# A change to a kernel

A Trainium2 kernel in raw Bass. Each change is traced through the code before it is run; then its result is given, and at the end why.

## The inputs

From the reference program:

~~~python
D_MODEL = 1024
BATCH = 1
SEQ = 256
DEPTH = 2
N_MIXERS = 2
SSM_EXPAND = 2
SSM_D_INNER = SSM_EXPAND * D_MODEL
SSM_HEADDIM = 64
SSM_N_HEADS = SSM_D_INNER // SSM_HEADDIM
SSM_N_GROUPS = 8
SSM_HEADS_PER_GROUP = SSM_N_HEADS // SSM_N_GROUPS
SSM_D_STATE = 128
SSM_CONV_K = 4
SSM_CHUNK = 128
SSM_CONV_DIM = SSM_D_INNER + 2 * SSM_N_GROUPS * SSM_D_STATE
SSM_IN_DIM = SSM_D_INNER + SSM_CONV_DIM + SSM_N_HEADS
ATTN_HEAD_DIM = 64
ATTN_N_HEADS = D_MODEL // (2 * ATTN_HEAD_DIM)
ATTN_V_DIM = 2 * ATTN_HEAD_DIM
ATTN_QKV_DIM = 3 * D_MODEL
ROT_DIM = ATTN_HEAD_DIM // 4
ROPE_THETA = 500000.0
Q_BLOCK = 128
MOE_GROUPS = 4
MOE_EXPERTS_PER_GROUP = 8
MOE_N_EXPERTS = MOE_GROUPS * MOE_EXPERTS_PER_GROUP
MOE_TOP_K = 2
MOE_D_FF = 512
MOE_BLOCK = 128
DEEPNORM_ALPHA = (2 * DEPTH) ** 0.25
DEEPNORM_BETA = (8 * DEPTH) ** -0.25
NORM_EPS = 1e-5
N_SSM_LAYERS = (DEPTH + N_MIXERS - 1) // N_MIXERS
N_ATTN_LAYERS = DEPTH // N_MIXERS
N_META = 16
EXPAND = 2
BLOCK = 128
def setup_inputs(seed=0):
    out = dict(first_inputs(seed))
    for name, value in second_inputs(seed + 1).items():
        if name != "x":
            out[name + "_2"] = value
    return out
def setup_inputs(seed=0):
    import zlib
    import numpy as np
    out = dict(_drawn_inputs(seed))
    spreads = {}
    factors = {'ssm_d': 5.437,
     'ssm_norm_w': 3.256,
     'attn_lam_k2': 3.53,
     'attn_subln_w': 5.825,
     'norm_g_2': 6.636,
     'mla_g_q_lat_2': 8.0,
     'mla_g_kv_lat_2': 8.0,
     'mla_g_qn_2': 8.0,
     'mla_g_kn_2': 8.0,
     'swa_g_qn_2': 8.0,
     'swa_g_kn_2': 8.0,
     'swa_sink_2': 8.0,
     'lru_b_a_2': 64.0,
     'lru_b_x_2': 63.924,
     'lru_conv_b_2': 8.0}
    for name, (base, spread) in spreads.items():
        noise = np.random.default_rng([zlib.crc32(name.encode()), seed]).standard_normal(out[name].shape)
        drawn = base * np.exp(spread * noise) if base else spread * noise
        out[name] = jnp.asarray(drawn.astype(out[name].dtype))
    for name, factor in factors.items():
        out[name] = (out[name] * factor).astype(out[name].dtype)
    return out
~~~

## The kernel

This version passes the check below. Parts that the changes do not touch are left out, as marked.

~~~python
import itertools
import math
from contextlib import ExitStack
import numpy as np
import concourse.bass as bass
from concourse import mybir
ALU = mybir.AluOpType
ACT = mybir.ActivationFunctionType
AXX = mybir.AxisListType.X
F32 = mybir.dt.float32
BF16 = mybir.dt.bfloat16
I32 = mybir.dt.int32
# ... lines 13 to 15 left out
FAST = 2
# ... lines 17 to 42 left out
class Sig:
    def __init__(self, sem, keys, after=None):
        self.sem, self.keys, self.raised, self.after = sem, list(keys), 0, after
        at = after.end if after else 0
        self.value = {k: at + i + 1 for i, k in enumerate(self.keys)}
        self.end = at + len(self.keys)
    def __call__(self, *key):
        return self.sem, self.value[key]
    def up(self, *key):
        assert self.keys[self.raised] == key, (self.keys[self.raised], key)
        assert not self.after or self.after.raised == len(self.after.keys)
        self.raised += 1
        return self.sem, 1
class Steps:
    def __init__(self, sem):
        self.sem, self.n = sem, 0
    def __call__(self):
        return self.sem, self.n
    def up(self):
        self.n += 1
        return self.sem, 1
# ... lines 64 to 69 left out
        before, self.gone[id(b)], self.at[key] = self.gone.get(id(b)), gone, b
# ... lines 71 to 85 left out
def each(*ranges):
    return list(itertools.product(*ranges))
# ... lines 88 to 92 left out
def area(t, at, shape):
    n = int(np.prod(shape))
    ap = t[:, at:at + n]
    if len(shape) == 2:
        ap = ap.rearrange("p (a b) -> p a b", a=shape[0])
    elif len(shape) == 3:
        ap = ap.rearrange("p (a b c) -> p a b c", a=shape[0], b=shape[1])
    elif len(shape) == 4:
        ap = ap.rearrange("p (a b c d) -> p a b c d", a=shape[0], b=shape[1], c=shape[2])
    return ap
# ... lines 103 to 111 left out
def build(nc, A, out):
    ctx = ExitStack()
    with ctx:
        def sb(name, shape, dt=F32):
            return ctx.enter_context(nc.sbuf_tensor(name, shape, dt))
        def sem(name):
            return ctx.enter_context(nc.semaphore(name))
        def sig(name, *ranges):
            return Sig(sem(name), each(*ranges))
        def then(before, *ranges):
            return Sig(before.sem, each(*ranges), before)
        ps = [ctx.enter_context(nc.psum_tensor(f"ps{i}", [128, 512], F32)) for i in range(8)]
        ring_t = sb("ring", [128, NSLOT, 4096])
# ... lines 125 to 139 left out
        xT, hm = xl[:, 0:3072].rearrange("p (k t) -> p k t", k=8), xl[:, 3072:4096]
# ... lines 141 to 167 left out
        vs, as_, gs = Steps(sem("dve_step")), Steps(sem("act_step")), Steps(sem("pool_step"))
        bc_in = sem("bc_in")
        NORMS = [(s, t) for s in ("m0", "f0", "m1", "f1") for t in range(2)]
        turned = Sig(sem("turned"), [(s, t, n) for s in ("m0", "f0", "m1") for t in range(2) for n in range(2)])
        xT_in = Sig(sem("xT_in"), turned.keys)
        ln_var, ln_rs = Sig(sem("ln_var"), NORMS), Sig(sem("ln_rs"), NORMS)
        ln_out = Sig(sem("ln_out"), [k + (i,) for k in NORMS for i in range(2)])
# ... lines 175 to 183 left out
        mm_seg, acT_in, dec_d = sig("mm_seg", range(2)), sig("acT_in", range(1)), sig("dec_d", G8, range(2))
# ... lines 185 to 188 left out
        mm_y, mm_off, yv_in, off_in = sig("mm_y", G8), sig("mm_off", G8), sig("yv_in", G8), sig("off_in", G8)
        gated, y_sq, y_var, y_rs = sig("gated", G8), sig("y_sq", G8), sig("y_var", G8), sig("y_rs", G8)
# ... lines 191 to 197 stand in the diff
        cnt_mm, flagged = sig("cnt_mm", L2), sig("flagged", L2)
        listed, tabled = sig("listed", L2, (-1, 0, 1) + tuple(range(2, NE // 2, 2))), then(acum_mm, L2)
        hb1_in, rest_in, hb2_in, hb3_in = (sig(n, L2) for n in ("hb1_in", "rest_in", "hb2_in", "hb3_in"))
        slot_mm, swt_in = sig("slot_mm", L2, P16), sig("swt_in", L2, P16)
        yh = Sig(sem("yh"), [(l, p, n) for l, p, n in each(L2, P16, range(2)) if n or p < NE // 2 - 1])
        gat_mm, xg0, xg1 = sig("gat_mm", L2, P16, range(2)), sig("xg0", L2, P16), sig("xg1", L2, P16)
        silu_in, hs_in = sig("silu_in", L2, P16), sig("hs_in", L2, P16)
        gate_mm = Sig(sem("gate_mm"), [(l, p, a) for l, p in each(L2, P16) for a in ((-1, 0, 1) if p == 1 else (0, 1))])
# ... lines 206 to 208 left out
        last_mm = Sig(sem("last_mm"), [(l, n, t) for l, t, n in each(L2, range(2), range(2))])
# ... lines 210 to 218 left out
        qkv_mm, qkv_in = Sig(sem("qkv_mm"), QKV), Sig(sem("qkv_in"), [(1, 2, 0), (1, 2, 1)])
        roped = Sig(sem("roped"), [(0, 0), (0, 1), ("t", 3), ("t", 4)] + LATER[0:4] + [(1, 0)] + LATER[4:8] + [(1, 1)])
# ... lines 221 to 235 stand in the diff
        ao_mm = sig("ao_mm", range(2), range(2), range(2))
        spl_abs, spl_ln = then(dt_abs, range(1)), then(dt_ln, range(1))
        ZR = [(0, 2), (0, 0), (0, 1), (1, 2), (1, 0), (1, 1)]
        z_sq, z_var, z_rs = Sig(y_sq.sem, ZR, y_sq), Sig(y_var.sem, ZR, y_var), Sig(sem("z_rs"), ZR)
        mz_in, mzT_in = then(ygT_in, range(1)), then(cs_in, range(1))
        mx_in = then(mzT_in, range(1))
        z_in = Sig(y_norm.sem, ZR[1:], y_norm)
        z_mm = Sig(tr_y.sem, [k + (n,) for k in ZR for n in range(2 if k[0] or k[1] < 2 else 1)], tr_y)
        zT_in = Sig(gated.sem, [k + (n,) for k in ZR[1:] for n in range(2)], gated)
        lat_mm = Sig(out_mm.sem, each((2, 0, 1), range(2)), out_mm)
# ... lines 246 to 251 left out
        lT_mm, lT_in = Sig(sem("lT_mm"), LT), Sig(sem("lT_in"), LT)
# ... lines 253 to 255 left out
        pq_mm, pk_mm = Sig(mm_y.sem, PQ, mm_y), Sig(mm_off.sem, [k for k in PQ if k[0] < 5], mm_off)
        pq_in = Sig(sem("pq_in"), [(u, t) for u in U8 for t in range(2 if u else 3)])
        pk_in = Sig(sem("pk_in"), [k for k in pq_in.keys if k[0] < 5])
        pq_m, pk_m, kp_u = then(dte_d, range(4, 8)), then(e_sub, (4,)), sig("kp_u", range(4))
        NR = [(0, 0), (1, 0)] + [x for u in range(1, 8) for x in ([(0, u), (1, u)] if u <= 4 else [(0, u)])]
        nr_sq, nr_var, nr_rs, nr_in = (Sig(sem(n), NR) for n in ("nr_sq", "nr_var", "nr_rs", "nr_in"))
        TU = [(i, u, j) for i, u in NR for j in range(3 if u < 4 else 2)]
        tu_mm, tu_in = Sig(sem("tu_mm"), TU), Sig(sem("tu_in"), TU)
        PAIRED = ((0, 0), (1, 0), (0, 1), (1, 1))
        es_mm = Sig(mm_seg.sem, [(u, *x) for u in range(4) for x in PAIRED + ((0, 2),)] + [
# ... lines 266 to 274 left out
        eo_mm = Sig(sem("eo_mm"), EO)
        eo_in = Sig(sem("eo_in"), [(0, 0), (0, 1), (0, 2), (1, 2), (1, 0), (1, 1)])
        oc_mm, og_mm, lr_mm = then(mm_conv, G8, range(2)), then(mm_z, G8, range(2)), then(tr_x, G8, G8)
        OUT = ((0, 0, 0, 512), (0, 1, 0, 512), (1, 0, 0, 512), (1, 1, 0, 256), (1, 1, 256, 256))
# ... lines 279 to 285 stand in the diff
        oo_in = Sig(yv_in.sem, [x[0:3] for x in OUT], yv_in)
        og_in, lr_in, lt_in = then(zs_in, G8, range(2)), then(mx_in, G8, G8), then(Bl_in, G8)
        la_in, rt_in = then(dec_e, G8), then(S0_in, G8)
        ix_in = Sig(y_rs.sem, [k for cb in G8 for k in ([("s", cb + 1)] if cb + 1 in HALVED else []) + [(cb,)]], y_rs)
        class Ring:
# ... lines 291 to 309 left out
            def before(self, *key):
                return self.chunks[key][2]
        ring = Ring()
# ... lines 313 to 323 left out
        for hf, n, last in WO:
# ... lines 325 to 366 left out
        for cb in range(8):
# ... lines 368 to 381 left out
        t1, t2 = m(2, 32), m(2, 32)
        ssq, rsg = m(4), m(4)
        wzdt = area(big, 0, (8, 288))
        def wo(hf, n):
            return kview(8, 512)(ring.view("wo", hf, n))
        def wflat(hf, n):
            return ring.view("wo", hf, n)[:, 0:3584]
        wsumv = ring.view("sum")[:, 0:3584]
# ... lines 390 to 403 left out
        zs, cv, cs = m(2, 2, 256), m(4, 256), m(2, 4, 256)
# ... lines 405 to 414 left out
        mx, mi, s4, mxg, shift = m(2, 8), m(2, 8), m(2, 8), m(2, 8), m(40)
# ... lines 416 to 462 left out
        s2 = [m(3, 2), m(3, 2)]
        mxn, sm, esk = [m(3), m(3)], [m(3), m(3)], m(3)
        spl, sp2, sp3 = m(32), m(32), m(32)
        zt = [area(work, 4608 + t * 1024, (1024,)) for t in range(3)]
        xTu = [area(work, 4608 + t * 1024, (8, 128)) for t in range(2)]
        zdiag = [area(work, 6656 + t * 128, (128,)) for t in range(2)]
        zjunk = [area(big, 1024 + i * 512, (512,)) for i in range(4)]
# ... lines 470 to 472 left out
        lat, junk = area(work, m.at, (3, 704)), area(work, m.at + 2112, (384,))
# ... lines 474 to 483 left out
        yT = area(big, 0, (16, 272))
        rt = lnb[:, :, :].rearrange("p a b -> p (a b)")
        squares = [sqb_q, area(rt, 576, (3, 2, 192))]
        cM, sM = area(rt, 0, (3, 32)), area(rt, 96, (3, 32))
        cS, sS = area(rt, 192, (3, 64)), area(rt, 384, (3, 64))
        m = Arena(work, 7680)
        xc, sgt = [m(2, 272), m(2, 272)], [m(2, 272), m(2, 272)]
        rr, tu, hf = [m(2, 2, 272), m(2, 2, 272)], m(2, 2, 272), m(2, 2, 272)
        m = Arena(tail, 8192)
        ii, aa, tt = ([m(2, 2, 272), m(2, 2, 272)] for _ in range(3))
        ysum2 = m(6, 128)
        wsum2 = [lnb[:, :, :].rearrange("p a n -> p (a n)"), area(work, 6528, (1024,))]
        gsums = [area(lnb[:, :, :].rearrange("p a n -> p (a n)"), 512 * i, (4, 128)) for i in range(4)]
        hsums = [area(big, 8 * 272 + 512 * i, (4, 128)) for i in range(4)]
# ... lines 498 to 501 left out
        def oo(hf, n):
            return kview(8, 512)(ring.view("oo", hf, n))
        def oflat(hf, n, c0=0, c1=3072):
            return ring.view("oo", hf, n)[:, c0:c1]
        def yo(t, hf):
            return yT[:, hf:12:2, 16 + t * 128:144 + t * 128]
# ... lines 508 to 514 left out
        oacc = {"p1": ps[2], "p6": ps[2], "p7": ps[2], "p5": ps[3], "c12": ps[3], "p3": ps[3],
                "p2": ps[7], "c11": ps[7], "c22": ps[5], "c21": ps[7], "p4": ps[7]}
        ab, eb, ob = Banks(ps), Banks(ps), Banks(ps)
# ... lines 518 to 525 left out
        def tensor_in(e, g, part):
            i = g % 2
# ... lines 528 to 534 stand in the diff
                lw = (wv[:, :, 256 + 128 * j:384 + 128 * j] if g else w0) if half == 0 else \
                    wb[:, :, 256 * j + 128 * i:256 * j + 128 * i + 128]
                if g == 0:
                    for ks in (range(4), range(4, 8)):
# ... lines 539 to 541 left out
                        elif j == 0:
# ... lines 543 to 560 left out
        def tensor_seven(e, g, half, j):
            x, y = ps[5], ps[2 + half]
            s1, s2, s4 = (wsums[half][:, i] for i in range(3))
            t1, t2, t3, t4 = xsums
            def product(b, at, w, x_):
                for k in range(4):
                    last = e.matmul(b[:, 128 * at:128 * at + 128], w[:, k, :], x_[:, k, :], start=k == 0, stop=k == 3)
# ... lines 568 to 574 stand in the diff
                product(x, 2, s2, t2).then_inc(*part_mm.up(g, half))
            else:
                e.wait_ge(*(cs_in(g - 1) if g > FAST else conv(g - 1, half)))
                product(y, 1, s1, t1)
                product(y, 2, wq(g, half, 1, 0), t3)
                product(y, 0, wq(g, half, 1, 1), t4)
                product(y, 3, s4, xq(1, 1)).then_inc(*mm_conv.up(g, half))
# ... lines 582 to 595 left out
        def tensor_scan(e, g, part):
            i = g % 2
            BT, CT = cs[:, i, 2, :], cs[:, i, 3, :]
# ... lines 599 to 631 left out
            elif part == 2:
# ... lines 633 to 649 left out
        def tensor_mix(e, name):
            lhs, rhs = {
                "p1": (ya(0, 0), wo(0, 0)), "p5": (ysum, kview(8, 512)(ring.view("sum"))), "p2": (ya(0, 1), wo(1, 0)),
                "p6": (ya(0, 0), wo(0, 0)), "p3": (ya(0, 1), wo(1, 1)), "p7": (ya(1, 0), wo(0, 1)),
                "p4": (ya(1, 1), wo(1, 0))}[name]
            if name == "p1":
# ... lines 656 to 661 stand in the diff
                e.wait_ge(*zs_in(7))
            elif name == "p6":
                e.wait_ge(*mix("t2"))
            elif name == "p3":
                e.wait_ge(*mix("s4"))
            elif name == "p7":
                e.wait_ge(*mix("r12"))
# ... lines 669 to 672 left out
        def tensor_last_group(e, name, t, n):
            if name == "c11":
                e.wait_ge(*ygT_in(7))
            elif name == "c22":
                e.wait_ge(*dec_d(7, 1))
                e.wait_ge(*ring("wo", 1, 1))
            elif name == "c12":
                e.wait_ge(*mix("r22"))
            else:
                e.wait_ge(*mix("c11"))
                e.wait_ge(*mix("t4"))
            for hf in range(2):
                last = e.matmul(oacc[name][:, :], ygT[:, 14 + hf, t * 128:(t + 1) * 128], wo(hf, n)[:, 7, :],
                                start=hf == 0 and name in ("c22", "c21"), stop=hf == 1, skip_group_check=True)
# ... lines 687 to 826 left out
        def tensor_down(e, l, p):
            e.wait_ge(*hT_in(l, p))
            for n in range(2):
                if ("md", p, n) == ASIDE[1]:
                    blocks = [aside[f // 2][:, 1024 * (f % 2):1024 * (f % 2) + 1024] for f in range(4)]
                    landed = {0: (aside_in, 64 * l + 64)}
                else:
                    v = ring.view("md", l, p, n)
                    blocks = [v[:, 1024 * f:1024 * f + 1024] for f in range(4)]
# ... lines 836 to 1007 left out
        def tensor_seven_qkv(e, w, bank, products):
            for i, (half, x, y) in enumerate(products):
                if i == 0:
                    b, before = ab.take(("seven", w, bank), in7[w](w, bank))
# ... lines 1012 to 1024 left out
        def tensor_seven_second(e, w):
            s1, s2, s3, s4 = xsums2
            t1, t2 = tsums[w]
# ... lines 1028 to 1030 left out
        def tensor_seven_rest(e, w):
            s1, s2, s3, s4 = xsums2
# ... lines 1033 to 1094 left out
        def tensor_attn_out(e, half, t, n, hps=(0, 1)):
# ... lines 1096 to 1583 left out
        def tensor_odd_halved(e, cb):
            s1, s2, s3, s4 = gsums
            t1, t2, t3, t4 = hsums
# ... lines 1587 to 1640 left out
        def tensor_odd_late(e, ks):
            for n, t, c, w in OUT:
# ... lines 1643 to 1647 left out
                if (n, t, c) == (1, 1, 0):
                    e.wait_ge(*odd_mix("r2b"))
# ... lines 1650 to 1654 left out
        def tensor_odd(e):
# ... lines 1656 to 1658 left out
            tensor_odd_first(e, "og", 0, 144)
# ... lines 1660 to 1662 left out
            tensor_odd_first(e, "og", 144, 272)
# ... lines 1664 to 1673 left out
            e.wait_ge(*y_in(6))
            tensor_odd_late(e, (12, 13))
            e.wait_ge(*y_in(7))
# ... lines 1677 to 1723 left out
        def scalar_cs(e, g):
            if g < FAST:
                e.wait_ge(*conv(g, 1))
                e.activation(cs[:, g % 2], cv, ACT.Silu).then_inc(*cs_in.up(g))
                return
# ... lines 1729 to 1736 stand in the diff
            if g > 1:
                e.wait_ge(*gated(g - 2))
            e.activation(zs[:, g % 2].rearrange("p t n -> p (t n)"), ps[7][:, :], ACT.Silu).then_inc(*zs_in.up(g))
# ... lines 1740 to 1742 left out
        def scalar_mamba(e):
# ... lines 1744 to 1747 left out
            e.activation(t1, t1, ACT.Exp, scale=-1.0).then_inc(*as_.up())
            e.wait_ge(*as_())
            e.activation(t2, t1, ACT.Ln, bias=1.0).then_inc(*dt_ln.up(0))
            e.wait_ge(*mm_z(0))
            e.activation(zs[:, 0, 0], ps[7][:, 0:256], ACT.Silu).then_inc(*as_.up())
            e.activation(zs[:, 0, 1], ps[5][:, 0:256], ACT.Silu).then_inc(*zs_in.up(0))
# ... lines 1754 to 1758 left out
            for g in range(8):
# ... lines 1760 to 1763 left out
                for t in range(2):
                    e.wait_ge(*dec_d(g, t))
# ... lines 1766 to 1792 left out
            e.activation(hm[0:16], hm[0:16], ACT.Copy, scale=mst[0:16, 0:1]).then_inc(*mz_in.up(0))
        def scalar_mixed(e, l, turn):
# ... lines 1795 to 1805 left out
            e.activation(s4[:, :, 4], s4[:, :, 3], ACT.Exp).then_inc(*e_exp.up(l))
# ... lines 1807 to 2089 left out
        def scalar_odd_gate(e, cb):
            if cb > 1:
                e.wait_ge(*y_in(cb - 2))
            for j in range(2):
                e.wait_ge(*og_mm(cb, j))
                e.activation(sgt[cb % 2][:, j, 16:272], eb["og", cb, j][:, 0:256], ACT.Silu).then_inc(*og_in.up(cb, j))
        def scalar_odd_halved(e, cb):
            e.wait_ge(*oc_in("og", cb, 1))
            for j in range(2):
                o = sgt[cb % 2][:, j, 16:272]
                e.activation(o, o, ACT.Silu).then_inc(*og_in.up(cb, j))
        def scalar_root(e, cb):
            e.wait_ge(*sq_in(cb))
            e.activation(tt[cb % 2], tt[cb % 2], ACT.Sqrt).then_inc(*rt_in.up(cb))
        def scalar_odd(e):
            scalar_odd_gate(e, 0)
            for cb in range(8):
# ... lines 2107 to 2109 left out
                for x, (ki, j, r) in enumerate(each(range(2), range(2), range(2))):
# ... lines 2111 to 2114 left out
                if cb > 1:
                    e.wait_ge(*y_in(cb - 2))
                for dst, scale, done in ((tt[i], spl, lt_in), (aa[i], sp3, la_in)):
                    for j, r in each(range(2), range(2)):
# ... lines 2119 to 2124 left out
                if cb in HALVED:
                    scalar_odd_halved(e, cb)
                if cb < 7 and cb + 1 not in HALVED:
# ... lines 2128 to 2142 left out
        def vector_first_sums(e, g, half):
            x = ps[5][:, :].rearrange("p (a n) -> p a n", a=4)
            e.wait_ge(*part_mm(g, half))
            e.tensor_copy(raw[:, 1], x[:, 0]).then_inc(*vs.up())
            e.wait_ge(*vs())
# ... lines 2148 to 2154 stand in the diff
                e.wait_ge(*vs())
                e.tensor_tensor(raw[:, 1], raw[:, 1], y[:, 3], ALU.add).then_inc(*vs.up())
# ... lines 2157 to 2159 left out
            if g:
                e.wait_ge(*cs_in(g - 1))
# ... lines 2162 to 2168 stand in the diff
                    e.wait_ge(*vs())
                    i = e.scalar_tensor_tensor(out=o[:, s:256], in0=b[:, 0:256 - s], scalar=C("conv_w", 4 * blk + 3 - s),
# ... lines 2171 to 2174 left out
        def vector_mix(e):
            e.wait_ge(*mix("s1"))
            e.tensor_tensor(ya(1, 0), ya(0, 0), ya(1, 0), ALU.subtract).then_inc(*mix.up("s3"))
            e.wait_ge(x_in[0], 48)
            e.wait_ge(*out_mm("p1"))
            e.scalar_tensor_tensor(out=hpart(0, 0), in0=hpart(0, 0), scalar=ALPHA, in1=oacc["p1"][:, :], op0=ALU.mult,
# ... lines 2181 to 2187 stand in the diff
                                   op1=ALU.add).then_inc(*mix.up("r22"))
        def vector_mixed_weights(e):
            e.wait_ge(*out_mm("p2"))
            e.wait_ge(*mix("s2"))
            e.tensor_tensor(ya(0, 1), ya(0, 1), ya(0, 0), ALU.subtract).then_inc(*mix.up("s4"))
            e.wait_ge(*mix("t2"))
            e.tensor_tensor(wflat(1, 0), wflat(1, 0), wflat(0, 0), ALU.subtract).then_inc(*mix.up("t4"))
        def vector_mixed_rows(e):
            def add(name, done, t, n, before):
                e.wait_ge(*out_mm(done))
                e.wait_ge(*mix(before))
                e.tensor_tensor(hpart(t, n), hpart(t, n), oacc[done][:, :], ALU.add).then_inc(*mix.up(name))
            def begin(name, done, t, n):
                e.wait_ge(*out_mm(done))
                e.scalar_tensor_tensor(out=hpart(t, n), in0=hpart(t, n), scalar=ALPHA, in1=oacc[done][:, :], op0=ALU.mult,
                                       op1=ALU.add).then_inc(*mix.up(name))
            def stats(name, t, n):
                e.wait_ge(*mix(name))
                e.bn_stats(st[:, t, n, :], hpart(t, n)).then_inc(*vs.up())
            begin("r12", "p6", 0, 1)
            add("c11", "c11", 0, 0, "r11")
            stats("c11", 0, 0)
            add("d22", "c22", 1, 1, "r22")
            add("c12", "p3", 0, 1, "r12")
            stats("c12", 0, 1)
            vector_ln_var(e, "m0", 0)
            vector_ln_rest(e, "m0", 0)
            begin("r21", "p7", 1, 0)
            add("c22", "p7", 1, 1, "d22")
# ... lines 2217 to 2220 left out
        def vector_mamba(e):
# ... lines 2222 to 2231 left out
            e.scalar_tensor_tensor(out=dt, in0=dt, scalar=0.0, in1=t2, op0=ALU.max, op1=ALU.add).then_inc(*vs.up())
# ... lines 2233 to 2241 left out
            for g in range(8):
                i, hs_ = g % 2, slice(4 * g, 4 * g + 4)
                x4 = ps[0][:, :].rearrange("p (t h q) -> p t h q", t=2, h=4)
                if g:
                    e.wait_ge(rows_in[g % 2], 16 * ((g + 1) // 2))
                    e.wait_ge(*mm_y(g - 1))
                    for t in range(2):
                        for hh in range(4):
# ... lines 2250 to 2252 left out
                            a.then_inc(*(dec_d.up(g, t) if hh == 3 else vs.up()))
# ... lines 2254 to 2266 left out
                if g == 7:
                    e.wait_ge(*ygT_in(6))
                    e.wait_ge(*mm_off(6))
                    e.tensor_tensor(ysum, ya(1, 0), ya(1, 1), ALU.add).then_inc(*mix.up("s1"))
                if g == 0:
                    vector_conv(e, 1, 0)
                    for t in range(2):
                        e.wait_ge(*mm_seg(t))
                        e.tensor_tensor(dec[:, t], ps[4 + t][:, :].rearrange("p (h l) -> p h l", h=4),
                                        bc(acum[:, t, hs_], 2, 128), ALU.subtract).then_inc(*dec_d.up(g, t))
                e.wait_ge(*mm_cb(g))
                e.wait_ge(*Bl_in(g))
                for t in range(2):
                    e.wait_ge(*dec_e(g, t))
                    e.tensor_tensor(dec[:, t], dec[:, t], bc(ps[1][:, 128 + 128 * t:256 + 128 * t], 1, 4),
# ... lines 2282 to 2297 stand in the diff
                    vector_mix(e)
                e.wait_ge(*mm_y(g))
# ... lines 2300 to 2675 left out
        def vector_seven_weights(e, w):
            t1, t2 = tsums[w]
# ... lines 2678 to 2688 left out
        def vector_seven_rows(e):
            s1, s2, s3, s4 = xsums2
# ... lines 2691 to 2958 left out
        def vector_odd_conv(e, cb):
# ... lines 2960 to 2962 left out
            for j in range(2):
                n, o = 2 * cb + j, xc[cb % 2][:, j, :]
# ... lines 2965 to 2967 left out
                for tap, (d0, d1, s0, s1) in ((0, (2, 272, 0, 270)), (1, (1, 272, 0, 271)), (3, (0, 271, 1, 272))):
                    e.wait_ge(*vs())
                    a = e.scalar_tensor_tensor(out=o[:, d0:d1], in0=b[:, s0:s1], scalar=C("lconv_w", 4 * n + tap),
                                               in1=o[:, d0:d1], op0=ALU.mult, op1=ALU.add)
                    a.then_inc(*(oc_in.up(cb, j) if tap == 3 else vs.up()))
        def vector_odd_sums(e):
            t1, t2, t3, t4 = hsums
            e.wait_ge(*zT_in(1, 1, 1))
            e.tensor_tensor(t1, xo2(0, 1), xo2(0, 0), ALU.subtract).then_inc(*vs.up())
            e.tensor_tensor(t3, xo2(1, 1), xo2(0, 1), ALU.subtract).then_inc(*vs.up())
            e.wait_ge(*vs())
            e.tensor_tensor(t2, xo2(1, 1), t1, ALU.subtract).then_inc(*vs.up())
            e.wait_ge(*vs())
            e.tensor_tensor(t4, xo2(1, 0), t2, ALU.subtract).then_inc(*oc_in.up("x"))
        def vector_odd_halved(e, cb):
            o, a, b = sgt[cb % 2], eb["og", cb, 0], eb["og", cb, 1]
            two = lambda x: x.rearrange("p (i n) -> p i n", i=2)
            first, second = o[:, :, 16:144], o[:, :, 144:272]
            across = two(o[:, :, :].rearrange("p j n -> p (j n)")[:, 144:432])[:, :, 0:128]
            e.wait_ge(*og_mm(cb, 0))
            if cb > 1:
                e.wait_ge(*y_in(cb - 2))
            e.tensor_copy(o[:, 1, 144:272], a[:, 0:128]).then_inc(*vs.up())
            e.wait_ge(*vs())
            e.tensor_tensor(first, two(a[:, 128:384]), bc(o[:, 1, 144:272], 1, 2), ALU.add).then_inc(*oc_in.up("og", cb, 0))
            e.wait_ge(*og_mm(cb, 1))
            e.wait_ge(*oc_in("og", cb, 0))
            e.tensor_tensor(second, two(b[:, 0:256]), bc(o[:, 1, 16:144], 1, 2), ALU.add).then_inc(*vs.up())
            e.wait_ge(*vs())
            e.tensor_tensor(across, two(b[:, 256:512]), second, ALU.add).then_inc(*vs.up())
            e.wait_ge(*vs())
            e.tensor_tensor(o[:, 1, 144:272], o[:, 1, 144:272], b[:, 0:128], ALU.add).then_inc(*oc_in.up("og", cb, 1))
# ... lines 3000 to 3009 left out
        def vector_odd_scan(e, cb):
# ... lines 3011 to 3016 left out
            if cb:
                e.wait_ge(*y_in(cb - 1))
            for j in range(2):
                e.tensor_tensor_scan(hf[:, j, 0, :], aa[i][:, j, 0, :], tt[i][:, j, 0, :], 0.0, ALU.mult,
                                     ALU.add).then_inc(*vs.up())
# ... lines 3022 to 3027 stand in the diff
            e.wait_ge(*vs())
            e.wait_ge(*og_in(cb, 1))
            e.tensor_tensor(yT[:, 2 * cb:2 * cb + 2, real], hf[:, :, 0, real], sgt[i][:, :, real],
                            ALU.mult).then_inc(*y_in.up(cb))
        def vector_odd_part(e, name, done, t, n, c=0):
            hh = h[:, t, n * 512 + c:n * 512 + 512]
            e.wait_ge(*oo_mm(done))
            e.tensor_tensor(hh, hh, eb["oo", OB[done]][:, c:512], ALU.add).then_inc(*odd_mix.up(name))
        def vector_odd_mix(e):
            e.wait_ge(*y_in(5))
            e.tensor_tensor(ysum2, yo(1, 0), yo(1, 1), ALU.add).then_inc(*odd_mix.up("s1"))
            e.wait_ge(*odd_mix("s1"))
            e.tensor_tensor(yo(1, 0), yo(0, 0), yo(1, 0), ALU.subtract).then_inc(*odd_mix.up("s3"))
            vector_odd_part(e, "r11", "p1", 0, 0)
            e.wait_ge(*odd_mix("s3"))
            e.tensor_tensor(yo(0, 0), ysum2, yo(0, 0), ALU.subtract).then_inc(*odd_mix.up("s2"))
            e.wait_ge(*odd_mix("t3"))
            e.tensor_tensor(oflat(0, 0), oflat(0, 1), oflat(0, 0), ALU.add).then_inc(*odd_mix.up("t2"))
        def vector_odd_mixed(e):
            vector_odd_part(e, "r22", "p5", 1, 1)
            e.wait_ge(*oo_mm("p2"))
            e.wait_ge(*odd_mix("s2"))
            e.tensor_tensor(yo(0, 1), yo(0, 1), yo(0, 0), ALU.subtract).then_inc(*odd_mix.up("s4"))
            e.wait_ge(*odd_mix("t2"))
            e.tensor_tensor(oflat(1, 0), oflat(1, 0), oflat(0, 0), ALU.subtract).then_inc(*odd_mix.up("t4"))
            vector_odd_part(e, "r12", "p6", 0, 1)
        def vector_odd(e):
            for x in ii + tt + aa:
                e.memset(x[:, :, 1, 0:16], 0.0).then_inc(*vs.up())
            e.wait_ge(*vs())
# ... lines 3058 to 3064 stand in the diff
                if cb < 7:
                    vector_odd_conv(e, cb + 1)
                if cb == 7:
# ... lines 3068 to 3082 stand in the diff
            vector_odd_part(e, "r2b", "p7", 1, 1, 256)
            for n, t, c, w in OUT:
# ... lines 3085 to 3087 left out
                e.wait_ge(*odd_mix("r2b"))
                e.tensor_tensor(hh, hh, eb["oo", own][:, 0:w], ALU.add).then_inc(*oo_in.up(n, t, c))
# ... lines 3090 to 3105 left out
        def pool_rsqrt(e, x, before, done):
# ... lines 3107 to 3109 left out
            e.wait_ge(*before)
            e.tensor_tensor(x, x, n[0:x.shape[0]], ALU.pow).then_inc(*done)
        def pool_x_sums(e):
            t1, t2, t3, t4 = xsums
# ... lines 3114 to 3116 left out
            e.tensor_tensor(t1, xq(0, 1), xq(0, 0), ALU.subtract).then_inc(*gs.up())
            e.wait_ge(*gs())
            e.tensor_tensor(t2, xq(1, 1), t1, ALU.subtract).then_inc(*gs.up())
            e.tensor_tensor(t3, xq(1, 1), xq(0, 1), ALU.subtract).then_inc(*gs.up())
            e.wait_ge(*gs())
            e.tensor_tensor(t4, xq(1, 0), t2, ALU.subtract).then_inc(*sums_in.up("x"))
        def pool_sums(e, g, half):
            s1, s2, s4 = (wsums[half][:, i] for i in range(3))
            e.wait_ge(*(ring("BC", g // 2) if half else ring("w", g)))
            e.wait_ge(*(part_mm(g - 1, half) if g > FAST else mm_conv(g - 2, half)))
            e.tensor_tensor(wq(g, half, 1, 0), wq(g, half, 0, 0), wq(g, half, 1, 0), ALU.subtract).then_inc(*gs.up())
            e.wait_ge(*gs())
            e.tensor_tensor(s2, wq(g, half, 1, 1), wq(g, half, 1, 0), ALU.subtract).then_inc(*gs.up())
            e.wait_ge(*mm_conv(g - 1, half))
# ... lines 3131 to 3141 stand in the diff
                pool_rsqrt(e, rs_[:, t:t + 1], ln_var("m0", t), ln_rs.up("m0", t))
            for t in range(2):
                pool_rsqrt(e, rs_[:, t:t + 1], ln_var("f0", t), ln_rs.up("f0", t))
            for hg, hp in each(range(2), range(2)):
# ... lines 3146 to 3151 left out
            e.memset(hm, 0.0).then_inc(*hm_zero.up(0))
            e.memset(kp[:, 2, :], 0.0).then_inc(*gs.up())
            e.memset(vb[0][:, 2, :, :], 0.0).then_inc(*gs.up())
            e.memset(cqT[:, :, 272:288], 0.0).then_inc(*gs.up())
            e.memset(ckT[:, :, 272:288], 0.0).then_inc(*gs.up())
            e.wait_ge(*gs())
# ... lines 3158 to 3160 left out
            for t in (2, 0, 1):
                pool_rsqrt(e, s2[0][:, t, :], l_var(t), l_rs.up(t))
            e.wait_ge(*rz_in(1))
            e.memset(pt[0][:, 2, :], 0.0).then_inc(*gs.up())
            e.wait_ge(*gs())
            e.memset(pt[1][:, 2, :], 0.0).then_inc(*padded.up(0))
            for u in range(5):
                T = 2 if 0 < u < 4 else 3
                if u:
                    pool_rsqrt(e, s2[0][:, 0:T], nr_var(0, u), nr_rs.up(0, u))
# ... lines 3171 to 3182 left out
            for cb in range(8):
                if cb + 1 in HALVED:
                    e.wait_ge(*ring("ow", cb + 1))
                    if cb:
                        e.wait_ge(*og_mm(cb, 1))
                    e.tensor_tensor(g1, gw2(cb + 1, 1, 0), gw2(cb + 1, 1, 1), ALU.add).then_inc(*gs.up())
                    e.tensor_tensor(g3, gw2(cb + 1, 0, 0), gw2(cb + 1, 1, 0), ALU.subtract).then_inc(*gs.up())
                    e.wait_ge(*gs())
                    e.tensor_tensor(g2, g1, gw2(cb + 1, 0, 0), ALU.subtract).then_inc(*gs.up())
                    e.wait_ge(*gs())
# ... lines 3193 to 3195 left out
                e.tensor_tensor(ii[cb % 2], ii[cb % 2], bc(xc[cb % 2], 2, 2), ALU.mult).then_inc(*ix_in.up(cb))
        def sync_load(e, w, *key):
            if ring.before(*key):
                e.wait_ge(*ring.before(*key))
# ... lines 3200 to 3334 left out
    cb = np.zeros((128, 8, 128), f)
# ... lines 3336 to 3446 left out
~~~

## The check

Each version is built for the chip and then run in the instruction-level simulator with its race detector on. The run must end, and the outputs must be finite and agree with the reference within bounds. A version can fail by a data race, a semaphore race, a deadlock, NaN or inf, wrong values, a read of memory that it has not written, or a refusal by the build. The simulator fills memory that was never written with NaN and refuses most reads of bytes that still belong to an earlier tile.

## Change 1, to the kernel above

~~~diff
--- before.py
+++ after.py
@@ -191,7 +191,7 @@
         y_norm, tr_y, ygT_in = sig("y_norm", G8), sig("tr_y", G8), sig("ygT_in", G8)
         MIX = ("p1", "p5", "p2", "p6", "c11", "c22", "c12", "c21", "p3", "p7", "p4")
         out_mm = sig("out_mm", MIX)
-        mix = sig("mix", ("t1", "t3", "s1", "s3", "r11", "s2", "t2", "r22", "s4", "t4", "r12", "c11", "d22", "c12", "r21",
+        mix = sig("mix", ("s1", "s3", "r11", "s2", "t2", "r22", "s4", "t4", "r12", "c11", "d22", "c12", "r21",
                           "c22", "c21"))
         L2, P16 = range(2), range(NE // 2)
         rank_mm, ranked = sig("rank_mm", L2, range(2)), sig("ranked", L2, range(2))
@@ -221,15 +221,15 @@
         TQK = [(0, 0), (0, 1), (1, 0), (1, 1)]
         qkT_mm = Sig(sem("qkT_mm"), [k + (i,) for k in TQK for i in range(2)])
         qkT_in = Sig(sem("qkT_in"), qkT_mm.keys)
-        part_mm = sig("part_mm", range(FAST, 8), (0,))
-        first_sums = sig("first_sums", range(FAST, 8), (0,))
+        part_mm = sig("part_mm", range(FAST, 8), range(2))
+        first_sums = sig("first_sums", range(FAST, 8), range(2))
         seven_mm = Sig(part_mm.sem, [(w, "a") for w in range(3)] + [(w, b) for w in range(3) for b in "bcd"], part_mm)
         seven_in = Sig(first_sums.sem, [("t", 0), ("x",), ("t", 1), (0, "a"), (1, "a"), ("t", 2), (2, "a")] + [
             (w, b) for w in range(3) for b in "bcd"], first_sums)
         mm7, in7 = (seven_mm,) * 3 + (qkv_mm,) * 2, (seven_in,) * 3 + (roped,) * 2
         sc_mm, sc_max, sc_exp = then(seven_mm, H8, range(2)), then(seven_in, H8), sig("sc_exp", H8, range(2))
         p_in, pT_mm, pT_in, av_mm, av_in = (sig(n, H8) for n in ("p_in", "pT_mm", "pT_in", "av_mm", "av_in"))
-        sums_in = Sig(sem("sums_in"), [("x",)] + each(range(FAST, 8), (0,)))
+        sums_in = Sig(sem("sums_in"), [("x",)] + each(range(FAST, 8), range(2)) + [("t1",), ("t3",)])
         sl_rs = then(sums_in, range(2), range(2))
         sl_var, sl_in = (sig(n, range(2), range(2)) for n in ("sl_var", "sl_in"))
         oT_mm, oT_in = sig("oT_mm", range(2), range(2)), sig("oT_in", range(2), range(2))
@@ -279,7 +279,7 @@
         SEVEN = ("p1", "p5", "p2", "p6", "p3", "p7", "p4")
         oo_mm = Sig(mm_cb.sem, [(x,) for x in SEVEN] + [x[0:3] for x in OUT], mm_cb)
         odd_mix = then(mix, ("t1a", "t1", "t3", "s1", "s3", "r11", "s2", "t2", "r22", "s4", "t4", "r12", "r21", "r2b"))
-        HALVED = range(1, 6)
+        HALVED = range(1, 5)
         oc_in = Sig(gained.sem, [(0, 0), (0, 1), ("x",)] + [k for cb in range(1, 8) for k in [(cb, 0), (cb, 1)] + (
             [("og", cb, 0), ("og", cb, 1)] if cb in HALVED else [])], gained)
         sq_in, b_in, y_in = then(xd_in, G8), then(dec_d, G8), then(dec_in, G8)
@@ -528,7 +528,7 @@
             wv = kview(8, 512)(ring.view("w", g))
             wb = kview(8, 512)(ring.view("BC", g // 2))
             half, j = part // 2, part % 2
-            if half == 0 and g >= FAST:
+            if half < 2 and g >= FAST:
                 tensor_seven(e, g, half, j)
             elif half < 2:
                 w0 = kview(8, 128)(ring.view("w", 0)[:, 1024 * j:1024 * j + 1024])
@@ -568,7 +568,10 @@
                 return last
             if j == 0:
                 e.wait_ge(*(ring("BC", g // 2) if half else ring("w", g)))
-                e.wait_ge(*(first_sums(g - 1, 0) if g > FAST else dec_d(0, 1)))
+                if half:
+                    e.wait_ge(*first_sums(g, 0))
+                else:
+                    e.wait_ge(*(first_sums(g - 1, 1) if g > FAST else dec_d(0, 1)))
                 product(x, 0, wq(g, half, 0, 0), xq(0, 0))
                 product(x, 1, wq(g, half, 0, 1), xq(1, 0))
                 e.wait_ge(*sums_in(g, half))
@@ -656,6 +659,7 @@
                 e.wait_ge(*ring("wo", 0, 0))
                 e.wait_ge(*ygT_in(6))
             elif name == "p5":
+                e.wait_ge(*sums_in("t1"))
                 e.wait_ge(*mix("s1"))
             elif name == "p2":
                 e.wait_ge(*ring("wo", 1, 0))
@@ -1729,8 +1733,7 @@
             e.wait_ge(*mm_off(g - 2))
             for half in range(2):
                 e.wait_ge(*conv(g, half))
-                i = e.activation(cs[:, g % 2, 2 * half:2 * half + 2].rearrange("p a n -> p (a n)"),
-                                 cv[:, 2:4].rearrange("p a n -> p (a n)") if half else ps[2][:, :], ACT.Silu)
+                i = e.activation(cs[:, g % 2, 2 * half:2 * half + 2].rearrange("p a n -> p (a n)"), ps[2 + half][:, :], ACT.Silu)
                 i.then_inc(*(cs_in.up(g) if half else as_.up()))
         def scalar_z(e, g):
             e.wait_ge(*mm_z(g))
@@ -2148,7 +2151,7 @@
             e.tensor_tensor(raw[:, 0:4:2], bc(raw[:, 1], 1, 2), x[:, 1:3], ALU.add).then_inc(*first_sums.up(g, half))
             e.wait_ge(*first_sums(g, half))
         def vector_conv(e, g, half, blocks=(0, 1)):
-            if g >= FAST and half == 0:
+            if g >= FAST and 0 in blocks:
                 y = ps[2 + half][:, :].rearrange("p (a n) -> p a n", a=4)
                 e.wait_ge(*mm_conv(g, half))
                 e.tensor_tensor(raw[:, 1:4:2], bc(raw[:, 2], 1, 2), y[:, 1:3], ALU.add).then_inc(*vs.up())
@@ -2162,7 +2165,7 @@
             for j in blocks:
                 blk = 2 * g + j if half == 0 else 16 + 8 * j + g
                 b, o = ps[2 + half][:, j * 256:(j + 1) * 256], cv[:, 2 * half + j, :]
-                if g >= FAST and half == 0:
+                if g >= FAST:
                     b, o = raw[:, 2 * j:2 * j + 2].rearrange("p a n -> p (a n)"), b
                 e.tensor_scalar(o, b, C("conv_w", 4 * blk + 3), C("conv_b", blk), ALU.mult, ALU.add).then_inc(*vs.up())
                 for s in range(1, 4):
@@ -2181,7 +2184,7 @@
                                    op1=ALU.add).then_inc(*mix.up("r11"))
             e.wait_ge(*mix("s3"))
             e.tensor_tensor(ya(0, 0), ysum, ya(0, 0), ALU.subtract).then_inc(*mix.up("s2"))
-            e.wait_ge(*mix("t3"))
+            e.wait_ge(*sums_in("t3"))
             e.tensor_tensor(wflat(0, 0), wflat(0, 1), wflat(0, 0), ALU.add).then_inc(*mix.up("t2"))
             e.wait_ge(*out_mm("p5"))
             e.scalar_tensor_tensor(out=hpart(1, 1), in0=hpart(1, 1), scalar=ALPHA, in1=oacc["p5"][:, :], op0=ALU.mult,
@@ -2282,16 +2285,9 @@
                                     ALU.mult).then_inc(*(vs.up() if t == 0 else dec_in.up(g)))
                 if 0 < g < 7:
                     vector_first_sums(e, g + 1, 0)
-                    if g == 5:
-                        e.wait_ge(*ring.before("sum"))
-                        e.wait_ge(*ring("wo", 0, 0))
-                        e.wait_ge(*ring("wo", 0, 1))
-                        e.tensor_tensor(wsumv, wflat(0, 1), wflat(0, 0), ALU.subtract).then_inc(*mix.up("t1"))
-                    elif g == 6:
-                        e.wait_ge(*ring("wo", 1, 1))
-                        e.wait_ge(*mix("t1"))
-                        e.tensor_tensor(wflat(0, 1), wflat(1, 1), wflat(0, 1), ALU.subtract).then_inc(*mix.up("t3"))
                     vector_conv(e, g + 1, 0)
+                if 0 < g < 7:
+                    vector_first_sums(e, g + 1, 1)
                 if g < 7:
                     vector_conv(e, g + 1, 1, (0,))
                 else:
@@ -3022,6 +3018,8 @@
                 back = slice(271, 15, -1)
                 e.tensor_tensor_scan(hf[:, j, 1, back], aa[i][:, j, 1, back], tt[i][:, j, 1, back], 0.0, ALU.mult,
                                      ALU.add).then_inc(*vs.up())
+            if cb + 2 in HALVED:
+                vector_odd_halved(e, cb + 2)
             e.wait_ge(*vs())
             real = slice(16, 272)
             e.tensor_tensor(hf[:, :, 0, real], hf[:, :, 0, real], hf[:, :, 1, real], ALU.add).then_inc(*vs.up())
@@ -3058,7 +3056,14 @@
             vector_odd_conv(e, 0)
             vector_odd_sums(e)
             for cb in range(8):
-                if cb == 6:
+                if cb == 5:
+                    e.wait_ge(*og_mm(4, 1))
+                    e.wait_ge(*ring("oo", 0, 0))
+                    e.wait_ge(*ring("oo", 0, 1))
+                    e.tensor_tensor(wsum2[0], oflat(0, 1, 0, 2048), oflat(0, 0, 0, 2048), ALU.subtract
+                                    ).then_inc(*odd_mix.up("t1a"))
+                    e.tensor_tensor(wsum2[1], oflat(0, 1, 2048), oflat(0, 0, 2048), ALU.subtract).then_inc(*odd_mix.up("t1"))
+                elif cb == 6:
                     e.wait_ge(*ring("oo", 1, 1))
                     e.wait_ge(*odd_mix("t1"))
                     e.tensor_tensor(oflat(0, 1), oflat(1, 1), oflat(0, 1), ALU.subtract).then_inc(*odd_mix.up("t3"))
@@ -3068,15 +3073,9 @@
                     vector_odd_mix(e)
                 if cb:
                     vector_odd_scan(e, cb - 1)
-                if cb + 1 in HALVED:
-                    vector_odd_halved(e, cb + 1)
+                elif 1 in HALVED:
+                    vector_odd_halved(e, 1)
                 vector_odd_square(e, cb)
-                if cb == 5:
-                    e.wait_ge(*ring("oo", 0, 0))
-                    e.wait_ge(*ring("oo", 0, 1))
-                    e.tensor_tensor(wsum2[0], oflat(0, 1, 0, 2048), oflat(0, 0, 0, 2048), ALU.subtract
-                                    ).then_inc(*odd_mix.up("t1a"))
-                    e.tensor_tensor(wsum2[1], oflat(0, 1, 2048), oflat(0, 0, 2048), ALU.subtract).then_inc(*odd_mix.up("t1"))
             vector_odd_mixed(e)
             vector_odd_scan(e, 7)
             vector_odd_part(e, "r21", "p7", 1, 0)
@@ -3131,11 +3130,30 @@
             e.wait_ge(*gs())
             e.tensor_tensor(s4, wq(g, half, 0, 1), s2, ALU.subtract).then_inc(*gs.up())
             e.tensor_tensor(s1, s2, wq(g, half, 0, 0), ALU.add).then_inc(*sums_in.up(g, half))
+        def pool_mix_weights(e, name):
+            if name == "t1":
+                e.wait_ge(*ring.before("sum"))
+                e.wait_ge(*ring("wo", 0, 0))
+                e.wait_ge(*ring("wo", 0, 1))
+                out, a, b = wsumv, wflat(0, 1), wflat(0, 0)
+                e.wait_ge(*dec_d(6, 1))
+            else:
+                e.wait_ge(*ring("wo", 1, 1))
+                e.wait_ge(*sums_in("t1"))
+                out, a, b = wflat(0, 1), wflat(1, 1), wflat(0, 1)
+                e.wait_ge(*dec_d(7, 1))
+            for m in range(7):
+                c = slice(512 * m, 512 * m + 512)
+                i = e.tensor_tensor(out[:, c], a[:, c], b[:, c], ALU.subtract)
+                i.then_inc(*(sums_in.up(name) if m == 6 else gs.up()))
         def gpsimd(e):
             pool_x_sums(e)
             for g in range(8):
                 if g + 2 < 8:
-                    pool_sums(e, g + 2, 0)
+                    for half in range(2):
+                        pool_sums(e, g + 2, half)
+                if g > 5:
+                    pool_mix_weights(e, "t1" if g == 6 else "t3")
                 pool_rsqrt(e, rsg[:, 0:2], y_var(g), y_rs.up(g))
             pool_rsqrt(e, mst[0:16, 0:1], z_var(0, 2), z_rs.up(0, 2))
             for t in range(2):
~~~

### Trace

1. The diff, hunk by hunk.
- `mix` loses "t1" and "t3" (values shift).
- `part_mm`, `first_sums` and `sums_in` gain half 1; `sums_in` also gains ("t1",) and ("t3",).
- `HALVED` becomes 1..4.
- `tensor_in` and `tensor_seven`: half 1 also takes the seven-product path (ps[5], ps[3]).
- "p5" waits on `sums_in("t1")`.
- `scalar_cs` reads ps[2 + half], so ps[3] replaces `cv` for half 1.
- `vector_conv`: half 1 goes through `raw` and writes PSUM.
- `vector_mix` waits on `sums_in("t3")`.
- `vector_mamba`: t1 and t3 removed, `vector_first_sums(e, g + 1, 1)` added.
- `vector_odd_scan`: a call `vector_odd_halved(e, cb + 2)` in its middle.
- `vector_odd`: t1a/t1 moved to the top of cb 5; halved call moved.
- `gpsimd`: `pool_sums` for both halves, plus `pool_mix_weights`.

2. Key order of `sums_in`. `Sig.up` asserts the order. Pool at g = 0 raises (2,0), (2,1); at g = 3 (5,0), (5,1); at g = 5 (7,0), (7,1); at g = 6 ("t1"), at g = 7 ("t3"). The list is x, (2,0)..(7,1), t1, t3. They agree. `mix` now begins s1, s3, r11, s2, t2, which is the order of `vector_mix`.

3. ps[5] with two halves. Half 0 of group g waits for `first_sums(g - 1, 1)`, or `dec_d(0, 1)` at g = 2; half 1 waits for `first_sums(g, 0)`. `vector_first_sums` raises that with the last instruction that reads x, so the bank is drained before each reuse. "c22" also uses ps[5] and waits on `dec_d(7, 1)`, raised by vector at g = 7, after `first_sums(7,1)` at g = 6. Closed.

4. `raw` shared by the halves. At vector g = 1: sums(2,0), conv(2,0), sums(2,1), conv(2,1,(0,)). The new copy writes raw[:, 1], which block j = 0 of conv(2,0) read. Block j = 1 has `e.wait_ge(*vs())` ahead of each tap, which covers block 0's counted steps. raw[:, 0:4:2] is written after a further `vs()` wait; block 1's last reader is an earlier instruction of the same engine, whose queue the Trainium skill describes as strict FIFO. No true read-after-write is left open. The later call with blocks (1,) skips the sums because of `0 in blocks`; where it stands is in left-out lines.

5. ps[3] now read by ScalarE. Could "p5" (oacc ps[3]) write while `scalar_cs(7)` reads it? Previously only vector read ps[3] there. "p1" writes ps[2], which `scalar_cs(7)` read already in the old code with the half just before this one; "p1" precedes "p5" in `MIX`. The wait that orders "p1" is in left-out lines, so this rests on an unseen line. For groups above 2, `e.wait_ge(*(cs_in(g - 1) if g > FAST else conv(g - 1, half)))` protects ps[3] from the next group's products.

6. Pool's mix weights. Seven slices of 512 columns cover 0:3584, the extent of `wsumv` and `wflat`; column block 7, used by `tensor_last_group`, stays untouched. SBUF operands only, legal for GpSimd. "t3" overwrites wflat(0,1) after waiting on `sums_in("t1")`, which read it. "t2" waits on `sums_in("t3")`, "p5" on `sums_in("t1")`. "p7" waits on r12, after t2 on vector, hence after t3. Pool reaches t1 after y_rs(5) and waits for dec_d(6,1), which vector raises early in g = 6, so no cycle shows in the printed lines.

7. The odd layer's sums. `wsum2[0]` and `gsums` share `lnb`; the last halved group is now 4, and the moved block waits on `og_mm(4, 1)` before writing. t1a, t1, then t3 at cb 6 keep `odd_mix` in order.

8. The moved halved call. The new lines in `vector_odd_scan(e, cb)` are `if cb + 2 in HALVED:` / `vector_odd_halved(e, cb + 2)`, placed after the backward scans and before `e.wait_ge(*vs())` and the product that ends in `y_in.up(cb)`. `vector_odd_halved(e, cb)`, unchanged, holds `if cb > 1:` / `e.wait_ge(*y_in(cb - 2))`. Does the index meet the signal of the very scan it stands in?

By hand, `vector_odd`:
- cb = 0: no scan; the `elif` runs halved(1). Its `cb > 1` is false, so no y_in wait. `oc_in` order is (1,0), (1,1), ("og",1,0), ("og",1,1), as required after conv(1).
- cb = 1: `vector_odd_scan(e, 0)`. 2 is in range(1, 5), so halved(2) runs, and 2 > 1 gives `e.wait_ge(*y_in(0))`.

y_in = then(dec_in, G8). dec_in has eight keys, so y_in(0) is value 9 on that semaphore. The printed raiser of y_in(0) is the last instruction of scan(0), on this same vector queue, after the wait. `Sig.up` asserts key order and the keys are G8 only, so no other instruction can legitimately have raised it: a second up of key (0,) would trip the assertion. The semaphore stands at 8.

In the old order, halved(cb + 1) ran after scan(cb - 1) returned, with y_in(cb - 1) already issued. The move puts it ahead.

9. Does anything release it? The queue is in order, so VectorE stops at the wait for value 9. ScalarE's `scalar_odd_gate` and `scalar_root`, Pool's later steps and the output products all wait in turn on vector. The middle trip scan(1) would meet the same with halved(3) and y_in(1); scan(2) with halved(4) and y_in(2). From scan(3) on, 5 is not in `HALVED`.

10. Weighing. The Mamba half shows no fault in the printed lines; its one open place is the unseen wait before "p1". The self-wait in scan(0) needs no timing: VectorE waits for an increment that its own later instruction makes, on every schedule. The builder's assertions count only key order, which stays right, so nothing printed stops it at trace time. The forecast is a hang in the second layer at the first halved group after group 1.

Verdict before the run: it deadlocks (chance of passing: 3 in 100).

### Result

The version deadlocked.

~~~text
DeadlockException: Deadlock detected!
simulate(): machine quiescent with 17 timeline(s) still parked — deadlock:
  Core 0: DVE waits for an instruction of its own.
  The program has branches, so an instruction said to be still to come may never run.
  Core 0: DVE is stuck at I-11460 (TensorCopy, kernel.py:2986): dec_in (Sem148) is 8 and must be >= 9. DVE I-11474 (TensorTensor, kernel.py:3028) would add 1, but comes 8 instructions after this wait, on the same engine; 7 more instructions would add to it.
  Core 0: ACT is stuck at I-13215 (Activation, kernel.py:2115): tr_x (Sem135) is 30 and must be >= 31. PE I-7126 (Matmult, kernel.py:1613) would add 1, but PE is stuck at it; 41 more instructions would add to it.
  Core 0: PE is stuck at I-7126 (Matmult, kernel.py:1613): conv (Sem131) is 31 and must be >= 32. DVE I-11462 (TensorTensor, kernel.py:2988) would add 1, but comes 1 instruct
~~~

## Trying a fix

Step 8 found it: dec_in at 8 against 9 is y_in(0), DVE I-11460 the first copy of halved(2), I-11474 the product of scan(0). That product reads the sgt buffer halved(2) overwrites, so the call must follow it; dropping the wait would corrupt the gate.

~~~diff
--- before.py
+++ after.py
@@ -3019,6 +3019,4 @@
                 e.tensor_tensor_scan(hf[:, j, 1, back], aa[i][:, j, 1, back], tt[i][:, j, 1, back], 0.0, ALU.mult,
                                      ALU.add).then_inc(*vs.up())
-            if cb + 2 in HALVED:
-                vector_odd_halved(e, cb + 2)
             e.wait_ge(*vs())
             real = slice(16, 272)
@@ -3028,4 +3026,6 @@
             e.tensor_tensor(yT[:, 2 * cb:2 * cb + 2, real], hf[:, :, 0, real], sgt[i][:, :, real],
                             ALU.mult).then_inc(*y_in.up(cb))
+            if cb + 2 in HALVED:
+                vector_odd_halved(e, cb + 2)
         def vector_odd_part(e, name, done, t, n, c=0):
             hh = h[:, t, n * 512 + c:n * 512 + 512]
~~~

Each wait for y_in(cb - 2) now follows its raiser, and sgt is overwritten only after its last read. The call still comes after conv(cb + 2), so the key order of oc_in holds, and the vs() wait still covers the backward scans. What the hang hid is the t1a and t1 block now at the top of cb 5: its ring waits could depend on later vector work in left-out lines. That is the main risk, and it looks modest. Chance of passing: 85 in 100.

The patched version passed the check.

The run confirms that the patch cures the deadlock and that the cb 5 block, a guess at left-out lines in the forecast, does not hang; no hunk was tested alone, and the patched version was not run on a chip. The patch puts the halved call back in the order it had before the change, directly after the product, and leaves the other hunks in place. Given up is the call's place ahead of the product.

## Why change 1 failed

The rule comes from code and message: an in-order queue cannot get past a wait for a count that only its own later instructions can bring. Before the change the same wait was harmless, because the loop called halved group cb + 1 only after scan cb - 1 had returned.

A chip would hang too (not run): the Trainium skill's PSUM page calls VectorE's queue strict FIFO.

The trace in hindsight. The forecast was right, by the real cause. Step 8 decided it.

Step 10 is false in "The builder's assertions count only key order": `Sig.up` also asserts `self.after.raised == len(self.after.keys)`. That check holds here, so the conclusion stands.

Step 5, and step 10 in "the unseen wait before "p1"", overlooked that the waits of "p1" itself are printed in the diff, `ring("wo", 0, 0)` and `ygT_in(6)`; only what puts `scalar_cs(7)` ahead of them stands in left-out lines. The patched version keeps the Mamba hunks and passed, so that doubt is settled for the simulator only.

To carry over. When a call is moved ahead of instructions that raise signals, put the indices of each trip into every wait the call makes, and check that none needs a count that comes only from an instruction further down this same queue, directly or through another queue that waits for it.
